# A change to a kernel

A Trainium2 kernel in Tile. Each change is traced through the code before it is run; then its result is given, and at the end why.

## The inputs

From the reference program:

~~~python
D_MODEL = 2048
BATCH = 1
SEQ = 256
DEPTH = 2
D_GROUP = D_MODEL // 2
HEAD_DIM = 128
N_MLSTM = D_GROUP // HEAD_DIM
RWKV_HEAD = 64
N_RWKV = D_GROUP // RWKV_HEAD
N_RET = D_GROUP // HEAD_DIM
N_GDN = D_GROUP // HEAD_DIM
RWKV_DECAY_RANK = max(32, int(round(1.8 * D_GROUP ** 0.5 / 32)) * 32)
RWKV_AAA_RANK = RWKV_DECAY_RANK
RWKV_GATE_RANK = max(32, int(round(0.6 * D_GROUP ** 0.8 / 32)) * 32)
CONV_WIDTH = 4
CHUNK = 64
D_FF = ((8 * D_MODEL + 767) // 768) * 256
ALPHA = (2 * DEPTH) ** 0.25
BETA = (8 * DEPTH) ** -0.25
LN_EPS = 1e-5
RWKV_LN_EPS = 64e-5
ROPE_BASE = 10000.0
RET_GAMMA_BASE = 5.0
A_SIZES = (D_GROUP, D_GROUP, D_GROUP, D_GROUP, N_MLSTM, N_MLSTM)
B_SIZES = (D_GROUP, D_GROUP, D_GROUP, RWKV_DECAY_RANK, RWKV_AAA_RANK, RWKV_GATE_RANK)
C_SIZES = (D_GROUP, D_GROUP, D_GROUP, D_GROUP)
D_SIZES = (D_GROUP, D_GROUP, D_GROUP, D_GROUP, N_GDN, N_GDN)
A_COLS = sum(A_SIZES)
B_COLS = sum(B_SIZES)
C_COLS = sum(C_SIZES)
D_COLS = sum(D_SIZES)
~~~

The reference program's inputs, by name, type and shape:

~~~text
x: float32 [1, 256, 2048]
c: float32 [1, 2048]
positions: int32 [1, 256]
ada_w: float32 [2, 2, 2048, 6144]
ada_b: float32 [2, 2, 6144]
ln_g: float32 [2, 2, 2048]
ln_b: float32 [2, 2, 2048]
ab_w_in: float32 [1, 2048, 7472]
ab_w_out: float32 [1, 2048, 2048]
mlstm_conv_w: float32 [1, 4, 2048]
mlstm_gate_b: float32 [1, 16]
mlstm_norm_g: float32 [1, 1024]
rwkv_mu: float32 [1, 3360]
rwkv_w0: float32 [1, 1024]
rwkv_w2: float32 [1, 64, 1024]
rwkv_a0: float32 [1, 1024]
rwkv_a2: float32 [1, 64, 1024]
rwkv_g2: float32 [1, 160, 1024]
rwkv_k_k: float32 [1, 1024]
rwkv_k_a: float32 [1, 1024]
rwkv_r_k: float32 [1, 1024]
rwkv_ln_g: float32 [1, 1024]
rwkv_ln_b: float32 [1, 1024]
cd_w_in: float32 [1, 2048, 8208]
cd_w_out: float32 [1, 2048, 2048]
ret_norm_g: float32 [1, 1024]
gdn_conv_w: float32 [1, 4, 3072]
gdn_a_log: float32 [1, 8]
gdn_dt_bias: float32 [1, 8]
gdn_norm_g: float32 [1, 1024]
ffn_w_gate: float32 [2, 2048, 5632]
ffn_w_up: float32 [2, 2048, 5632]
ffn_w_down: float32 [2, 5632, 2048]
~~~

## The kernel

This version passes the check below. Parts that the changes do not touch are left out, as marked.

~~~python
import math
from contextlib import ExitStack
import numpy as np
import concourse.bass as bass
from concourse import mybir
F32 = mybir.dt.float32
F32R = mybir.dt.float32r
I32 = mybir.dt.int32
AF = mybir.ActivationFunctionType
ALU = mybir.AluOpType
AX = mybir.AxisListType
PSUM = bass.MemoryType.PSUM
DRAM = bass.MemoryType.DRAM
P = 128
T = 256
NT = T // P
D = 2048
KT = D // P
KG = D // 512
DFF = 5632
NFB = DFF // 512
THIRDS = (4, 4, 3)
ALPHA = 4.0 ** 0.25
LN_EPS = 1e-5
DH = 128
DECAY = -math.exp(-0.5)
LEVELS = (2, 4, 8, 16, 32, 64)
COLS = {}
_n = 0
for _name, _w in [("c", 16), ("lng", 64), ("lnb", 64), ("mu_r", 8), ("mu_k", 8), ("mu_v", 8), ("mu_w", 1),
                  ("mu_a", 1), ("mu_g", 1), ("a0", 8), ("k_k", 8), ("k_a", 8), ("r_k", 8), ("rlng", 8),
                  ("rlnb", 8), ("mconv", 64), ("mng", 8), ("gconv", 96), ("retng", 8), ("gdng", 8)]:
    COLS[_name] = (_n, _w)
    _n += _w
NCOLS = _n
CONS = {}
_n = 0
for _name, _w in [("ident", 128), ("cum", 256), ("tr", 128), ("ones", 128), ("sl", 128), ("m2", 128), ("m2t", 128),
                  ("lev", 64 * len(LEVELS)), ("bones", 128), ("hsel", 2), ("freq", 64)]:
    CONS[_name] = (_n, _w)
    _n += _w
NCONS = _n
def constants():
    i = np.arange(P)
    c = np.zeros((P, NCONS), np.float32)
    def put(name, a):
        o, w = CONS[name]
        c[:, o:o + w] = a
    u, t = i[:, None], i[None, :]
    put("ident", np.eye(P))
    after = ((u > 63) & (u <= t)).astype(np.float64) - ((u <= 63) & (u > t))
    before = ((u > 63) & (u < t)).astype(np.float64) - ((u <= 63) & (u >= t))
    put("cum", DECAY * np.concatenate([after, before], 1))
    put("tr", u <= t)
    put("ones", 1.0)
    put("sl", u > t)
    put("m2", (u // 2 == t // 2) & (t <= u))
    put("m2t", (u // 2 == t // 2) & (u <= t))
    lev = []
    for b in LEVELS:
        j = np.arange(64)
        s = (j // b) * 2 * b + j % b
        lev.append((u // (2 * b) == s[None] // (2 * b)) & (u % (2 * b) >= b))
    put("lev", np.concatenate(lev, 1))
    put("bones", u // 64 == t // 64)
    put("hsel", u // 64 == np.arange(2)[None])
    put("freq", (10000.0 ** (-np.arange(64) / 64.0)).astype(np.float32)[None])
    s, t = i[:, None].astype(np.float64), np.arange(T)[None].astype(np.float64)
    ret = np.zeros((8, P, 384), np.float32)
    for h in range(8):
        lg = np.log1p(-np.exp2(-5.0 - h))
        e = np.where(t >= s, np.exp(lg * np.maximum(t - s, 0.0)), 0.0) * DH ** -0.5
        ret[h] = np.concatenate([e, e[:, :P]], 1)
    return c, ret
def blocks(w, columns):
    out = []
    for cols in columns:
        sub = w[:, cols]
        out.append(sub.reshape(-1, 4, P, len(cols)).transpose(0, 2, 1, 3).reshape(-1, P, 4 * len(cols)))
    return np.ascontiguousarray(np.concatenate(out, 0))
def span(a, n):
    return list(range(a, a + n))
def lay_out(x, c, positions, ada_w, ada_b, ln_g, ln_b, ab_w_in, ab_w_out, mlstm_conv_w, mlstm_gate_b, mlstm_norm_g,
# ... lines 84 to 88 left out
    f["x"] = x2
    f["xt"] = np.ascontiguousarray(x2.reshape(T, KT, P).transpose(2, 1, 0)).reshape(P, KT * T)
    f["pos"] = np.ascontiguousarray(positions[0].reshape(NT, P).T)
    cols = np.zeros((P, NCOLS), np.float32)
    def put(name, a):
        o, w = COLS[name]
        cols[:, o:o + w] = a
    def col(v):
        return v.reshape(-1, P).T
    put("c", col(c[0]))
    put("lng", np.concatenate([col(ln_g[l, s]) for l in range(2) for s in range(2)], 1))
    put("lnb", np.concatenate([col(ln_b[l, s]) for l in range(2) for s in range(2)], 1))
    mu = rwkv_mu[0]
    put("mu_r", col(mu[:1024]))
    put("mu_k", col(mu[1024:2048]))
    put("mu_v", col(mu[2048:3072]))
    lr = mu[3072:]
    cols[:64, COLS["mu_w"][0]] = lr[:64]
    cols[:64, COLS["mu_a"][0]] = lr[64:128]
    cols[64:96, COLS["mu_a"][0]] = lr[256:288]
    cols[:, COLS["mu_g"][0]] = lr[128:256]
    for name, a in [("a0", rwkv_a0), ("k_k", rwkv_k_k), ("k_a", rwkv_k_a), ("r_k", rwkv_r_k), ("rlng", rwkv_ln_g),
                    ("rlnb", rwkv_ln_b), ("mng", mlstm_norm_g), ("retng", ret_norm_g), ("gdng", gdn_norm_g)]:
        put(name, col(a[0]))
    put("mconv", mlstm_conv_w[0].reshape(4, 16, P).transpose(2, 1, 0).reshape(P, 64))
    put("gconv", gdn_conv_w[0].reshape(4, 24, P).transpose(2, 1, 0).reshape(P, 96))
    f["cols"] = cols
    f["rows"] = np.concatenate([mlstm_gate_b[0], gdn_a_log[0], gdn_dt_bias[0]])[None]
    f["lnrow"] = np.ascontiguousarray(np.stack([ln_g.reshape(4, D), ln_b.reshape(4, D)], 1).reshape(8, D))
    f["cons"], f["ret"] = constants()
    w = ada_w.reshape(4, D, 3 * D)
    pieces = [span(512 * g, 512) + span(D + 512 * g, 512) for g in range(4)] + [span(2 * D + 1024 * g, 1024) for g in range(2)]
    order = np.array(sum(pieces, []))
    a = w[:, :, order].reshape(4, 8, 2, P, 6, 1024).transpose(0, 4, 1, 3, 2, 5)
    f["ada"] = np.ascontiguousarray(a).reshape(4 * 6 * 8, P, 2048)
    f["adab"] = np.ascontiguousarray(ada_b.reshape(4, 3 * D)[:, order].reshape(24, 1024))
    b0 = 4112
    w = ab_w_in[0]
    low = span(b0 + 3072, 128) + span(b0 + 3328, 32) + span(b0 + 3200, 128) + span(4096, 16)
    f["w_low"] = blocks(w, [low])
    tiles = sum([span(b0 + 1024 * j + 128 * c, 128) for c in range(8) for j in range(3)], [])
    bl = [tiles[512 * i:512 * i + 512] for i in range(6)]
    for g in range(2):
        bl += [span(1024 * j + 512 * g, 512) for j in (0, 1, 3, 2)]
    f["w_ab"] = blocks(w, bl)
    w = cd_w_in[0]
    f["w_z0"] = blocks(w, [span(8192, 16) + span(7168, 256)])
    f["w_z1"] = blocks(w, [span(7168 + 256, 256)])
    bl = [span(4096 + 1024 * j, 512) for j in range(3)]
    bl += [span(4096 + 1024 * j + 512, 512) for j in range(3)] + [span(7168 + 512, 512)]
    for g in range(2):
        bl += [span(1024 * j + 512 * g, 512) for j in (0, 1, 3, 2)]
    f["w_cd"] = blocks(w, bl)
    for name, w in (("o_ab", ab_w_out[0]), ("o_cd", cd_w_out[0])):
        f[name] = np.concatenate([blocks(w[r:r + 1024], [span(512 * n, 512) for n in range(4)]) for r in (1024, 0)], 0)
    gu, dn = [], []
    for l in range(2):
        for j in range(NFB):
            gu += [blocks(ffn_w_gate[l], [span(512 * j, 512)]), blocks(ffn_w_up[l], [span(512 * j, 512)])]
        k0 = 0
        for n in THIRDS:
            dn.append(blocks(ffn_w_down[l][512 * k0:512 * (k0 + n)], [span(512 * j, 512) for j in range(4)]))
            k0 += n
    f["gu"] = np.concatenate(gu, 0)
    f["dn"] = np.concatenate(dn, 0)
    f["lw"] = np.concatenate([rwkv_w2[0], rwkv_w0], 0)
    f["la"] = np.concatenate([rwkv_a2[0], rwkv_g2[0][128:]], 0)
    f["lg"] = np.ascontiguousarray(rwkv_g2[0][:128])
    return f
class Trunk:
    def __init__(self, tc, ins, out, stack):
        self.tc, self.nc, self.ins, self.out = tc, tc.nc, ins, out
        def pool(name, bufs, **kw):
            return stack.enter_context(tc.tile_pool(name=name, bufs=bufs, **kw))
        self.fix = pool("fix", 1)
        self.raw_p = pool("raw", 3)
        self.split_p = pool("split", 3)
        self.h_p = pool("hp", 4)
        self.a_p = pool("ap", 5)
        self.y_p = pool("yp", 3)
        self.acc_p = pool("accp", 1)
        self.mix = pool("mix", 1)
        self.ps_g = pool("psg", 4, space=PSUM)
        self.ps_m = pool("psm", 4, space=PSUM)
        self.dram = pool("scratch", 1, space=DRAM)
        self.n = 0
    def name(self, s):
        self.n += 1
        return f"{s}_{self.n}"
    def bank(self, gemm=False):
        if gemm:
            return self.ps_g.tile([P, 512], F32, tag="g", name=self.name("g"))
        return self.ps_m.tile([P, 512], F32, tag="m", name=self.name("m"))
    def a8(self, shape, dt=F32):
        return self.a_p.tile(shape, dt, tag="a", name=self.name("a"))
    def y8(self, shape):
        return self.y_p.tile(shape, F32, tag="y", name=self.name("y"))
    def q4(self, shape):
        return self.mix.tile(shape, F32, tag="q4", bufs=5, name=self.name("q"))
    def t2(self, shape):
        return self.mix.tile(shape, F32, tag="t2", bufs=4, name=self.name("t"))
    def t1(self, shape):
        return self.mix.tile(shape, F32, tag="t1", bufs=5, name=self.name("s"))
    def own(self, shape, tag, bufs):
        return self.mix.tile(shape, F32, tag=tag, bufs=bufs, name=self.name(tag))
    def tiny(self, shape, tag="tiny", bufs=12):
        return self.mix.tile(shape, F32, tag=tag, bufs=bufs, name=self.name("v"))
    def col(self, name, i=0, rows=P, base=0):
        o, w = COLS[name]
        return self.cols[base:base + rows, o + i:o + i + 1]
    def con(self, name, rows=P):
        o, w = CONS[name]
        return self.cons[:rows, o:o + w]
    def setup(self):
        nc, fix = self.nc, self.fix
        self.cols = fix.tile([P, NCOLS], F32, name="cols_sb")
        nc.sync.dma_start(self.cols[:], self.ins["cols"])
        self.cons = fix.tile([P, NCONS], F32, name="cons_sb")
        nc.sync.dma_start(self.cons[:], self.ins["cons"])
        self.ident = self.con("ident")
        self.sc = fix.tile([P, 16], F32, name="silu_c")
        o = COLS["c"][0]
        nc.scalar.activation(self.sc[:], self.cols[:, o:o + 16], AF.Silu)
        o = COLS["mu_r"][0]
        self.keep = fix.tile([P, 27], F32, name="one_less_mu")
        nc.vector.tensor_scalar(self.keep[:], self.cols[:, o:o + 27], -1.0, 1.0, ALU.mult, ALU.add)
        self.nkk = fix.tile([P, 16], F32, name="minus_kk")
        nc.vector.tensor_scalar(self.nkk[:, 0:8], self.cols[:, COLS["k_k"][0]:COLS["k_k"][0] + 8], -1.0, None, ALU.mult)
        nc.vector.tensor_scalar(self.nkk[:, 8:16], self.cols[:, COLS["k_a"][0]:COLS["k_a"][0] + 8], -1.0, 1.0, ALU.mult, ALU.add)
        self.rows = fix.tile([P, 32], F32, name="rows_sb")
        nc.sync.dma_start(self.rows[:], self.ins["rows"].to_broadcast([P, 32]))
        self.sh = fix.tile([P, 32], F32, name="shift_scale")
        self.ab = fix.tile([P, 32], F32, name="affine")
        self.ada_next = 0
        self.ada_acc = None
    def ada(self, count):
        for _ in range(count):
            if self.ada_next < 192:
                self.ada_unit(self.ada_next)
                self.ada_next += 1
    def ada_unit(self, u):
        nc = self.nc
        piece, i = divmod(u, 8)
        sub, pc = divmod(piece, 6)
        if i == 0:
            self.ada_acc = self.acc_p.tile([P, 1024], F32, tag="acc", name=self.name("acc"))
            nc.gpsimd.memset(self.ada_acc[:], 0.0)
            nc.sync.dma_start(self.ada_acc[0:1, :], self.ins["adab"][piece:piece + 1, :])
            if pc == 4:
                self.gate = self.y8([P, D])
        acc = self.ada_acc
        w = self.raw(self.ins["ada"][u])
        for j in range(2):
            k = 2 * i + j
            nc.vector.scalar_tensor_tensor(acc[:], w[:, 1024 * j:1024 * j + 1024], self.sc[:, k:k + 1], acc[:], ALU.mult, ALU.add)
        if i < 7:
            return
        ones = self.con("ones")
        if pc < 4:
            b = self.bank()
            for j in range(8):
                nc.tensor.matmul(b[:, j:j + 1], acc[:, P * j:P * j + P], ones[:, 0:1], start=True, stop=True)
            s = slice(4 * pc, 4 * pc + 4)
            sh, a = self.sh, self.ab
            nc.vector.tensor_copy(sh[:, s], b[:, 0:4])
            sc = a[:, 4 * pc:4 * pc + 4]
            nc.vector.tensor_scalar(sc, b[:, 4:8], 1.0, None, ALU.add)
            bi = a[:, 16 + 4 * pc:16 + 4 * pc + 4]
            if sub == 0:
                nc.vector.tensor_copy(bi, sh[:, s])
            else:
                og, ob = COLS["lng"][0] + 16 * (sub - 1) + 4 * pc, COLS["lnb"][0] + 16 * (sub - 1) + 4 * pc
                nc.vector.tensor_tensor(bi, self.cols[:, ob:ob + 4], sc, ALU.mult)
                nc.vector.tensor_tensor(bi, bi, sh[:, s], ALU.add)
                nc.vector.tensor_tensor(sc, self.cols[:, og:og + 4], sc, ALU.mult)
        else:
            for j in range(2):
                b = self.bank()
                nc.tensor.matmul(b[:], ones, acc[:, 512 * j:512 * j + 512], start=True, stop=True)
                o = 1024 * (pc - 4) + 512 * j
                nc.vector.tensor_scalar(self.gate[:, o:o + 512], b[:], 1.0, None, ALU.add)
    def raw(self, src):
        w = self.raw_p.tile([P, 2048], F32, tag="raw", name=self.name("raw"))
        self.nc.sync.dma_start(w[:, :src.shape[-1]], src)
        return w
    def split(self, src, n):
        nc = self.nc
        with self.tc.high_priority(offset=2000):
            w = self.raw(src)
            parts = []
            for i in range(2):
                hi = self.split_p.tile([P, 1024], F32R, tag="hi", name=self.name("hi"))
                lo = self.split_p.tile([P, 1024], F32R, tag="lo", name=self.name("lo"))
                ws = w[:, 2 * n * i:2 * n * (i + 1)]
                nc.scalar.activation(hi[:, :2 * n], ws, AF.Copy)
                nc.vector.tensor_tensor(lo[:, :2 * n], ws, hi[:, :2 * n], ALU.subtract)
                parts.append((hi, lo))
        return parts
    def unit(self, src, n, act, banks, start, stop):
        parts = self.split(src, n)
        mm = self.nc.tensor.matmul
        for i in range(2):
            hi, lo = parts[i]
            for t in range(NT):
                ts = slice(P * t, P * t + P)
                for j in range(2):
                    k = 2 * i + j
                    ah, al = act[:, 0, k, ts], act[:, 1, k, ts]
                    wh, wl = hi[:, n * j:n * j + n], lo[:, n * j:n * j + n]
                    o = banks[t][:, :n]
                    first = start and k == 0
                    mm(o, ah, wh, start=first, stop=False)
                    mm(o, ah, wl, start=False, stop=False)
                    mm(o, al, wh, start=False, stop=stop and k == 3)
    def product(self, srcs, n, acts, ada=0.0):
        banks = [self.bank(True) for _ in range(NT)]
        m = len(srcs)
        for i, s in enumerate(srcs):
            self.unit(s, n, acts[i], banks, i == 0, i == m - 1)
            self.fill(ada)
        return banks
    def fill(self, rate):
        self.ada_credit = getattr(self, "ada_credit", 0.0) + rate
        while self.ada_credit >= 0.999 and self.ada_next < self.ada_limit:
            self.ada(1)
            self.ada_credit -= 1.0
    def scaled_into(self, act, k, src, scale):
        self.nc.scalar.activation(act[:, 0, k, :], src, AF.Copy, scale=scale)
        self.nc.vector.scalar_tensor_tensor(act[:, 1, k, :], src, scale, act[:, 0, k, :], ALU.mult, ALU.subtract)
    def into(self, act, ts, src, k=None):
        nc = self.nc
        nc.vector.tensor_copy(act[:, 0, k, ts], src)
        nc.vector.tensor_tensor(act[:, 1, k, ts], src, act[:, 0, k, ts], ALU.subtract)
    def first_h(self, g):
        nc = self.nc
        act = self.h_p.tile([P, 2, 4, T], F32R, tag="h", name=self.name("h"))
        for k2 in range(2):
            h32 = self.t2([P, 2, T])
            x = self.t2([P, 2, T])
            o = (4 * g + 2 * k2) * T
            nc.sync.dma_start(x[:], self.ins["xt"][:, o:o + 2 * T].rearrange("p (k t) -> p k t", k=2))
            for j in range(2):
                k = 4 * g + 2 * k2 + j
                nc.scalar.activation(h32[:, j, :], x[:, j, :], AF.Identity, bias=self.ab[:, 16 + k:17 + k], scale=self.ab[:, k:k + 1])
            self.into(act, slice(0, T), h32[:], slice(2 * k2, 2 * k2 + 2))
        return act
# ... lines 335 to 339 left out
        for _ in range(3):
# ... lines 341 to 359 left out
    def x_block(self, xsrc, t, n):
        xb = self.t2([P, 512])
        self.nc.sync.dma_start(xb[:], xsrc[P * t:P * t + P, 512 * n:512 * n + 512])
        return xb
    def first_sum(self, y, banks, n):
        for t in range(NT):
            self.nc.scalar.activation(y[t][:, 512 * n:512 * n + 512], banks[t][:], AF.Copy)
    def next_sum(self, y, banks, n):
        for t in range(NT):
            o = y[t][:, 512 * n:512 * n + 512]
            self.nc.vector.tensor_tensor(o, banks[t][:], o, ALU.add)
# ... lines 371 to 385 left out
    def norm(self, y, stats, sub):
        nc, v = self.nc, self.nc.vector
        last = sub == 3
        acts = None if last else [self.h_p.tile([P, 2, 4, T], F32R, tag="h", name=self.name("h")) for _ in range(KG)]
# ... lines 390 to 411 left out
        dst = self.out if last else self.dram.tile([T, D], F32, name=self.name("x"))
# ... lines 413 to 425 left out
    def ffn(self, l, x, h):
        nc, sub = self.nc, 2 * l + 1
        gu, dn = self.ins["gu"], self.ins["dn"]
        self.ada_limit = 48 * sub + 48 + 32
        rate = 48.0 / 88 if l == 0 else 16.0 / 64
        y = [self.y8([P, D]) for _ in range(NT)]
        stats = [self.tiny([P, 24], "st", 2) for _ in range(NT)]
        j0 = d0 = 0
        for third, m in enumerate(THIRDS):
            a = []
            for j in range(j0, j0 + m):
                u0 = (l * NFB + j) * 8
                banks = self.product([gu[u0 + i] for i in range(4)], 512, h, rate)
                gs = self.q4([P, NT, 512])
                for t in range(NT):
                    nc.scalar.activation(gs[:, t, :], banks[t][:], AF.Silu)
                banks = self.product([gu[u0 + 4 + i] for i in range(4)], 512, h, rate)
                act = self.a8([P, 2, 4, T], F32R)
                for t in range(NT):
                    nc.vector.tensor_tensor(gs[:, t, :], banks[t][:], gs[:, t, :], ALU.mult)
                    b = self.bank()
                    for k in range(4):
                        nc.tensor.transpose(b[:, P * k:P * k + P], gs[:, t, P * k:P * k + P], self.ident)
                    ts = slice(P * t, P * t + P)
                    bv = b[:].rearrange("p (k t) -> p k t", k=4)
                    nc.scalar.activation(act[:, 0, :, ts], bv, AF.Copy)
                    nc.vector.tensor_tensor(act[:, 1, :, ts], bv, act[:, 0, :, ts], ALU.subtract)
                a.append(act)
            for n in range(4):
                u0 = l * 44 + d0 + n * m
                banks = self.product([dn[u0 + i] for i in range(m)], 512, a, 0.0)
                if third == 0:
                    self.first_sum(y, banks, n)
                elif third == 1:
                    self.next_sum(y, banks, n)
                    self.residual(y, x, n)
                else:
                    self.last_sum(y, banks, n, stats)
            j0 += m
            d0 += 4 * m
        return self.norm(y, stats, sub)
# ... lines 467 to 496 left out
    def keep_upper(self, x, dims, strict):
        self.nc.gpsimd.affine_select(x, x, pattern=[[0, n] for n in dims] + [[1, P]], compare_op=ALU.is_gt if strict else ALU.is_ge,
                                     fill=0.0, base=0, channel_multiplier=-1)
    def unit_diagonal(self, x, n):
        self.nc.gpsimd.affine_select(x, x, pattern=[[0, n], [1, P]], compare_op=ALU.not_equal, fill=1.0, base=0, channel_multiplier=-1)
    def shifted(self, out, src, mu, rows=P):
        o = COLS[mu[0]][0] + mu[1] - COLS["mu_r"][0]
        self.nc.scalar.activation(out, src, AF.Copy, scale=self.keep[:rows, o:o + 1])
        self.nc.vector.scalar_tensor_tensor(out[:, 1:T], src[:, 0:T - 1], self.col(*mu, rows=rows), out[:, 1:T], ALU.mult, ALU.add)
    def rwkv_low(self, banks):
        nc = self.nc
        z = self.q4([P, NT, 288])
        self.g16 = self.fix.tile([P, NT, 16], F32, name="gates")
        for t in range(NT):
            nc.scalar.activation(z[:, t, :], banks[t][:, 0:288], AF.Copy)
            nc.vector.tensor_tensor(self.g16[:, t, :], banks[t][:, 288:304], self.rows[:, 0:16], ALU.add)
        lr = self.q4([P, 3, T])
        self.lr = lr
        b = [self.bank(), self.bank()]
        for t in range(NT):
            nc.tensor.transpose(b[0][:64, P * t:P * t + P], z[:, t, 0:64], self.ident)
            nc.tensor.transpose(b[0][:96, T + P * t:T + P * t + P], z[:, t, 64:160], self.ident)
            nc.tensor.transpose(b[1][:, P * t:P * t + P], z[:, t, 160:288], self.ident)
        self.shifted(lr[:64, 0, :], b[0][:64, 0:T], ("mu_w", 0), 64)
        self.shifted(lr[:96, 1, :], b[0][:96, T:2 * T], ("mu_a", 0), 96)
        self.shifted(lr[:, 2, :], b[1][:, 0:T], ("mu_g", 0))
        nc.vector.memset(lr[64:65, 0, :], 1.0)
        nc.scalar.activation(lr[:64, 0, :], lr[:64, 0, :], AF.Tanh)
        nc.scalar.activation(lr[64:96, 1, :], lr[64:96, 1, :], AF.Sigmoid)
        nc.scalar.activation(lr[:, 2, :], lr[:, 2, :], AF.Sigmoid)
    def rwkv_tiles(self, banks, block):
        nc = self.nc
        zt = []
        for t in range(NT):
            z = self.own([P, 512], "zt", 2)
            nc.scalar.activation(z[:], banks[t][:], AF.Copy)
            zt.append(z)
        for i in range(0, 4, 2):
            b = self.bank()
            for j in range(2):
                for t in range(NT):
                    nc.tensor.transpose(b[:, T * j + P * t:T * j + P * t + P], zt[t][:, P * (i + j):P * (i + j) + P], self.ident)
            for j in range(2):
                c, what = divmod(4 * block + i + j, 3)
                m = self.own([P, T], "z", 4)
                self.shifted(m[:], b[:, T * j:T * j + T], (("mu_r", "mu_k", "mu_v")[what], c))
                self.rkv[c, what] = m
    def rwkv_batch(self, i):
        nc = self.nc
        w = self.q4([P, 3, T])
        s = slice(T * i, T * i + T)
        nc.sync.dma_start(w[:65, 0, :], self.ins["lw"][:, s])
        nc.sync.dma_start(w[:96, 1, :], self.ins["la"][:, s])
        nc.sync.dma_start(w[:, 2, :], self.ins["lg"][:, s])
        b = self.bank()
        for t in range(NT):
            nc.tensor.matmul(b[:, T * t:T * t + T], self.lr[:65, 0, P * t:P * t + P], w[:65, 0, :], start=True, stop=True)
        sg = self.t2([P, NT, T])
        nc.scalar.activation(sg[:], b[:].rearrange("p (t c) -> p t c", t=NT), AF.Sigmoid)
        arbk = self.y8([P, 2, 2, 2, 256])
        return dict(i=i, w=w, sg=sg, ar=arbk[:, 0].rearrange("p c t (x s) -> p c t x s", x=2),
                    bk=arbk[:, 1].rearrange("p c x (t s) -> p c x t s", t=2), vb=self.q4([P, 2, 2, T]), bkt=self.t2([P, 2, 2, P]),
                    rho=self.tiny([P, NT, 4], "rho", 2), scol=self.tiny([P, 2], "scol", 2))
# ... lines 560 to 605 left out
    def rwkv_heads(self, B):
# ... lines 607 to 627 left out
        V = B["vb"][:, 0]
        yb = self.bank()
        s0 = None
# ... lines 631 to 676 left out
        for c in range(2):
            for t in range(NT):
                nc.tensor.transpose(b[:, T * c + P * t:T * c + P * t + P], yn[:, t, P * c:P * c + P], self.ident)
        gb = self.bank()
        for c in range(2):
            cc = 2 * B["i"] + c
            o = self.t1([P, T])
            nc.scalar.activation(o[:], b[:, T * c:T * c + T], AF.Identity, bias=self.col("rlnb", cc), scale=self.col("rlng", cc))
            v.tensor_tensor(o[:], o[:], B["vb"][:, 1, c, :], ALU.add)
            g = gb[:, T * c:T * c + T]
            mm(g, B["w"][:, 2, P * c:P * c + P], self.lr[:, 2, :], start=True, stop=False)
            mm(g, B["w"][64:96, 1, P * c:P * c + P], self.lr[64:96, 1, :], start=False, stop=True)
            v.tensor_tensor(o[:], g, o[:], ALU.mult)
            self.into(self.yT[2 + cc // 4], slice(0, T), o[:], cc % 4)
    def rwkv(self, h, rate):
        self.rkv = {}
        w = self.ins["w_low"]
        self.rwkv_low(self.product([w[i] for i in range(KG)], 304, h, rate))
        w = self.ins["w_ab"]
        B = None
        c = 0
        for blk in range(6):
            self.rwkv_tiles(self.product([w[4 * blk + i] for i in range(KG)], 512, h, rate), blk)
            while c < 8 and 3 * c + 2 < 4 * blk + 4:
                if c % 2 == 0:
                    B = self.rwkv_batch(c // 2)
                self.rwkv_front(B, c)
                if c % 2:
                    if c // 2 % 2 == 0:
                        self.yT[2 + c // 4] = self.a8([P, 2, 4, T], F32R)
                    self.rwkv_heads(B)
                c += 1
    def conv(self, banks, outs, wname, tile0):
        nc, v = self.nc, self.nc.vector
        zt = []
        for t in range(NT):
            z = self.own([P, 512], "zt", 2)
            nc.scalar.activation(z[:], banks[t][:], AF.Copy)
            zt.append(z)
        for i in range(0, 4, 2):
            b = self.bank()
            for j in range(2):
                for t in range(NT):
                    nc.tensor.transpose(b[:, T * j + P * t:T * j + P * t + P], zt[t][:, P * (i + j):P * (i + j) + P], self.ident)
            for j in range(2):
                z = b[:, T * j:T * j + T]
                c = 4 * (tile0 + i + j)
                o = self.t1([P, T])
                nc.scalar.activation(o[:], z, AF.Copy, scale=self.col(wname, c + 3))
                for d in (1, 2, 3):
                    v.scalar_tensor_tensor(o[:, d:T], z[:, 0:T - d], self.col(wname, c + 3 - d), o[:, d:T], ALU.mult, ALU.add)
                out = outs[i + j]
                nc.scalar.activation(out, o[:] if len(out.shape) == 2 else o[:].rearrange("p (t s) -> p t s", t=NT), AF.Silu)
    def heads_out(self, src, act, gname, tile0):
        nc = self.nc
        for i in range(0, 4, 2):
            b = self.bank()
            for j in range(2):
                for t in range(NT):
                    nc.tensor.transpose(b[:, T * j + P * t:T * j + P * t + P], src[:, t, P * (i + j):P * (i + j) + P], self.ident)
            for j in range(2):
                self.scaled_into(act, i + j, b[:, T * j:T * j + T], self.col(gname, tile0 + i + j))
    def mlstm_gates(self):
        nc, v, fix = self.nc, self.nc.vector, self.fix
        f = self.g16[:, :, 8:16]
        self.lf = fix.tile([P, NT, 8], F32, name="log_f")
        sp = self.tiny([P, NT, 8])
        self.softplus_neg(sp[:], f, [P, NT, 8])
        v.tensor_scalar(self.lf[:], f, 0.0, None, ALU.min)
        v.tensor_tensor(self.lf[:], self.lf[:], sp[:], ALU.subtract)
        b = self.bank()
        for t in range(NT):
            nc.tensor.transpose(b[:8, P * t:P * t + P], self.g16[:, t, 0:8], self.ident)
            nc.tensor.transpose(b[:8, T + P * t:T + P * t + P], self.lf[:, t, :], self.ident)
        it = self.t1([8, T])
        v.tensor_copy(it[:], b[:8, 0:T])
        m = self.t1([8, T])
        v.tensor_tensor_scan(m[:], b[:8, T:2 * T], it[:], 0.0, ALU.add, ALU.max)
        self.mneg = fix.tile([8, T], F32, name="minus_m")
        v.tensor_scalar(self.mneg[:], m[:], -1.0, None, ALU.mult)
        b = self.bank()
        for t in range(NT):
            nc.tensor.transpose(b[:, 8 * t:8 * t + 8], self.mneg[:, P * t:P * t + P], self.ident[:8, :8])
        self.emn = fix.tile([P, NT, 8], F32, name="exp_minus_m")
        nc.scalar.activation(self.emn[:], b[:, 0:16].rearrange("p (t h) -> p t h", t=NT), AF.Exp)
    def mlstm_weights(self, h):
# ... lines 763 to 767 left out
        L = self.t1([P, NT, P])
# ... lines 769 to 777 left out
        E = self.t2([P, 3, P])
# ... lines 779 to 787 left out
    def mlstm_group(self, g, w, h, rate):
        nc, v = self.nc, self.nc.vector
        mm = nc.tensor.matmul
        def product(i):
            u = 4 * (6 + 4 * g + i)
            return self.product([w[u + j] for j in range(KG)], 512, h, rate)
        qt, kt = self.q4([P, 4, T]), self.q4([P, 4, T])
        self.conv(product(0), [qt[:, j, :] for j in range(4)], "mconv", 4 * g)
        self.conv(product(1), [kt[:, j, :] for j in range(4)], "mconv", 8 + 4 * g)
        so = self.q4([P, NT, 512])
        for t, b in enumerate(product(2)):
            nc.scalar.activation(so[:, t, :], b[:], AF.Sigmoid)
        va = self.q4([P, NT, 4, P + 1])
        nc.gpsimd.memset(va[:, :, :, P:P + 1], 1.0)
        for t, b in enumerate(product(3)):
            nc.scalar.activation(va[:, t, :, 0:P], b[:].rearrange("p (h d) -> p h d", h=4), AF.Copy)
        nm = self.q4([P, NT, 4, P + 1])
        st = self.tiny([P, NT, 4, 2], "mv", 2)
        for j in range(4):
            E = self.mlstm_weights(4 * g + j)
            b = self.scores(qt[:, j, :], kt[:, j, :])
            v.scalar_tensor_tensor(E[:], b[:, 0:384].rearrange("p (a t) -> p a t", a=3), DH ** -0.5, E[:], ALU.mult, ALU.mult)
            b = self.bank()
            n = P + 1
            mm(b[:, 0:n], E[:, 0, :], va[:, 0, j, :], start=True, stop=True)
            mm(b[:, n:2 * n], E[:, 1, :], va[:, 0, j, :], start=True, stop=False)
            mm(b[:, n:2 * n], E[:, 2, :], va[:, 1, j, :], start=False, stop=True)
            nc.scalar.activation(nm[:, :, j, :], b[:, 0:2 * n].rearrange("p (t d) -> p t d", t=NT), AF.Copy)
            for t in range(NT):
                s6 = self.tiny([P, 6])
                v.bn_stats(s6[:], nm[:, t, j, 0:P])
                v.bn_aggr(st[:, t, j, :], s6[:])
        hs = slice(4 * g, 4 * g + 4)
        r, x, s, mb = (self.tiny([P, NT, 4]) for _ in range(4))
        v.scalar_tensor_tensor(r[:], nm[:, :, :, P], -1.0, nm[:, :, :, P], ALU.mult, ALU.max)
        v.tensor_tensor(r[:], r[:], self.emn[:, :, hs], ALU.max)
        v.reciprocal(r[:], r[:])
        v.tensor_tensor(x[:], r[:], r[:], ALU.mult)
        v.tensor_tensor(x[:], x[:], st[:, :, :, 1], ALU.mult)
        v.tensor_scalar(x[:], x[:], LN_EPS, None, ALU.add)
        self.rsqrt(s[:], x[:], [P, NT, 4])
        v.tensor_tensor(s[:], s[:], r[:], ALU.mult)
        for t in range(NT):
            for j in range(4):
                v.tensor_scalar(nm[:, t, j, 0:P], nm[:, t, j, 0:P], st[:, t, j, 0:1], s[:, t, j:j + 1], ALU.subtract, ALU.mult)
            v.tensor_tensor(so[:, t, :].rearrange("p (h d) -> p h d", h=4), nm[:, t, :, 0:P],
                            so[:, t, :].rearrange("p (h d) -> p h d", h=4), ALU.mult)
        self.yT[g] = self.a8([P, 2, 4, T], F32R)
        self.heads_out(so, self.yT[g], "mng", 4 * g)
    def gdn_gates(self, banks):
        nc, v, fix = self.nc, self.nc.vector, self.fix
        shape = [P, NT, 8]
        self.beta = fix.tile(shape, F32, name="beta")
        self.gl = fix.tile(shape, F32, name="log_alpha")
# ... lines 842 to 856 left out
        self.egc = fix.tile([P, 3, 8], F32, name="exp_sums")
        nc.scalar.activation(self.egc[:], b[:, 0:24].rearrange("p (t h) -> p t h", t=3), AF.Exp)
    def gdn_group(self, g, product, rest):
# ... lines 860 to 898 left out
        for t in range(NT):
            gb = self.bank()
            for j in range(4):
                L = self.own([P, P], "L", 2)
# ... lines 903 to 923 left out
        S = None
        for t in range(NT):
# ... lines 926 to 947 left out
            else:
# ... lines 949 to 953 left out
                S = self.t2([P, 4, P])
# ... lines 955 to 972 left out
    def rotations(self):
        nc, v = self.nc, self.nc.vector
        pi = self.fix.tile([P, NT], I32, name="positions")
        nc.sync.dma_start(pi[:], self.ins["pos"])
        pf = self.fix.tile([P, NT], F32, name="positions_f")
        v.tensor_copy(pf[:], pi[:])
        self.cos = self.fix.tile([P, NT, 64], F32, name="cos")
        self.sin = self.fix.tile([P, NT, 64], F32, name="sin")
        a, k = self.t1([P, NT, 64]), self.t1([P, NT, 64])
        for t in range(NT):
            v.tensor_scalar(a[:, t, :], self.con("freq"), pf[:, t:t + 1], None, ALU.mult)
        magic = 1.5 * 2.0 ** 23
        v.tensor_scalar(k[:], a[:], 1.0 / (2.0 * math.pi), magic, ALU.mult, ALU.add)
# ... lines 986 to 995 left out
        nc.scalar.activation(self.cos[:], a[:], AF.Sin)
    def rotated(self, banks):
        nc, v = self.nc, self.nc.vector
        rt = []
        for t in range(NT):
            z = banks[t][:].rearrange("p (h x d) -> p h x d", h=4, x=2)
            r = self.own([P, 4, 2, 64], "zt", 2)
            cs = self.cos[:, t, :].unsqueeze(1).to_broadcast([P, 4, 64])
            sn = self.sin[:, t, :].unsqueeze(1).to_broadcast([P, 4, 64])
            u, w = self.t1([P, 4, 64]), self.t1([P, 4, 64])
            v.tensor_tensor(r[:, :, 0, :], z[:, :, 0, :], cs, ALU.mult)
            v.tensor_tensor(u[:], z[:, :, 1, :], sn, ALU.mult)
            v.tensor_tensor(r[:, :, 1, :], z[:, :, 0, :], sn, ALU.mult)
            v.tensor_tensor(w[:], z[:, :, 1, :], cs, ALU.mult)
            nc.gpsimd.tensor_tensor(r[:, :, 0, :], r[:, :, 0, :], u[:], ALU.subtract)
            nc.gpsimd.tensor_tensor(r[:, :, 1, :], r[:, :, 1, :], w[:], ALU.add)
            rt.append(r)
        out = self.q4([P, 4, T])
        for i in range(0, 4, 2):
            b = self.bank()
            for j in range(2):
                for t in range(NT):
                    nc.tensor.transpose(b[:, T * j + P * t:T * j + P * t + P], rt[t][:, i + j].rearrange("p x d -> p (x d)"), self.ident)
            nc.scalar.activation(out[:, i:i + 2, :], b[:].rearrange("p (j t) -> p j t", j=2), AF.Copy)
        return out
    def retention_group(self, g, product):
        nc, v = self.nc, self.nc.vector
        mm = nc.tensor.matmul
# ... lines 1024 to 1033 left out
        for j in range(4):
# ... lines 1035 to 1038 left out
            b = self.bank()
            d = slice(P * j, P * j + P)
            mm(b[:, 0:P], tab[:, 0:P], vv[:, 0, d], start=True, stop=True)
            mm(b[:, P:T], tab[:, P:T], vv[:, 0, d], start=True, stop=False)
            mm(b[:, P:T], tab[:, T:T + P], vv[:, 1, d], start=False, stop=True)
            nc.scalar.activation(o[:, :, j, :], b[:, 0:T].rearrange("p (t d) -> p t d", t=NT), AF.Copy)
            for t in range(NT):
                s6 = self.tiny([P, 6])
                v.bn_stats(s6[:], o[:, t, j, :])
                v.bn_aggr(mv[:, t, j, :], s6[:])
        x, s = self.tiny([P, NT, 4]), self.tiny([P, NT, 4])
        v.tensor_scalar(x[:], mv[:, :, :, 1], LN_EPS, None, ALU.add)
        self.rsqrt(s[:], x[:], [P, NT, 4])
        for t in range(NT):
            for j in range(4):
                v.tensor_scalar(o[:, t, j, :], o[:, t, j, :], mv[:, t, j, 0:1], s[:, t, j:j + 1], ALU.subtract, ALU.mult)
            v.tensor_tensor(sg[:, t, :].rearrange("p (h d) -> p h d", h=4), o[:, t],
                            sg[:, t, :].rearrange("p (h d) -> p h d", h=4), ALU.mult)
        self.yT[g] = self.a8([P, 2, 4, T], F32R)
        self.heads_out(sg, self.yT[g], "retng", 4 * g)
    def mixer_ab(self, h, rate):
        self.yT = {}
        self.rwkv(h, rate)
        self.mlstm_gates()
        for g in range(2):
            self.mlstm_group(g, self.ins["w_ab"], h, rate)
    def mixer_cd(self, h, rate):
        self.yT = {}
        w = self.ins["w_z0"]
        self.gdn_gates(self.product([w[i] for i in range(KG)], 272, h, rate))
        self.rotations()
        w = self.ins["w_cd"]
        at = [0]
        def product():
            u = at[0]
            at[0] += KG
            return self.product([w[u + i] for i in range(KG)], 512, h, rate)
        def z23():
            w = self.ins["w_z1"]
            for t, b in enumerate(self.product([w[i] for i in range(KG)], 256, h, rate)):
                self.nc.scalar.activation(self.sz[0][:, t, T:2 * T], b[:, 0:T], AF.Silu)
        def z47():
            self.sz.append(self.q4([P, NT, 512]))
            for t, b in enumerate(product()):
                self.nc.scalar.activation(self.sz[1][:, t, :], b[:], AF.Silu)
        self.gdn_group(0, product, z23)
        self.gdn_group(1, product, z47)
        for g in range(2):
            self.retention_group(g, product)
    def mix_out(self, w, x, sub):
        y = [self.y8([P, D]) for _ in range(NT)]
        stats = [self.tiny([P, 24], "st", 2) for _ in range(NT)]
        for half in range(2):
            acts = [self.yT[2], self.yT[3]] if half == 0 else [self.yT[0], self.yT[1]]
            for n in range(4):
                u = 8 * half + 2 * n
                banks = self.product([w[u], w[u + 1]], 512, acts, 0.0)
                if half == 0:
                    self.first_sum(y, banks, n)
                    self.residual(y, x, n)
                else:
                    self.last_sum(y, banks, n, stats)
        return self.norm(y, stats, sub)
def body(tc, ins, out):
    with ExitStack() as stack:
        k = Trunk(tc, ins, out, stack)
        k.setup()
        k.ada_limit = 32
        h = []
        for g in range(KG):
            k.ada(8)
            h.append(k.first_h(g))
        x = ins["x"]
        k.ada_limit = 80
        k.mixer_ab(h, 48.0 / 59)
        x, h = k.mix_out(ins["o_ab"], x, 0)
        x, h = k.ffn(0, x, h)
        k.ada_limit = 176
        k.mixer_cd(h, 48.0 / 64)
        x, h = k.mix_out(ins["o_cd"], x, 2)
        k.ffn(1, x, h)
OUT = "y_out"
def kernel(**inputs):
    import concourse.bacc as bacc
    import concourse.tile as tile
    from concourse.bass_utils import run_bass_kernel_spmd
    arrays = lay_out(**{k: np.asarray(v) for k, v in inputs.items()})
    nc = bacc.Bacc("TRN2", target_bir_lowering=False, num_devices=1)
    ins = {k: nc.dram_tensor(k, a.shape, mybir.dt.from_np(a.dtype), kind="ExternalInput").ap() for k, a in arrays.items()}
    out = nc.dram_tensor(OUT, (T, D), F32, kind="ExternalOutput").ap()
    with tile.TileContext(nc) as tc:
        body(tc, ins, out)
    r = run_bass_kernel_spmd(nc, [arrays], core_ids=[0])
    return r.results[0][OUT].reshape(1, T, D)
~~~

## The check

Each version is built for the chip and then run in the instruction-level simulator with its race detector on. The run must end, and the outputs must be finite and agree with the reference within bounds. A version can fail by a data race, a semaphore race, a deadlock, NaN or inf, wrong values, a read of memory that it has not written, or a refusal by the build. The simulator fills memory that was never written with NaN and refuses most reads of bytes that still belong to an earlier tile. Tile gives a tile its slot at its first write; tiles of one tag take their slots in the order in which the code first writes them, while other ready work may be reordered; a deadlock over slots is found when the kernel is built. The race detector takes semaphore waits and drains, with what follows from them, as order. Queue order serves between TensorE's matmuls and transposes, except in the row-tile case below; on another engine it does not order a compute instruction's write after an earlier compute instruction's read, whatever the distance. It also counts as data races, when nothing orders them, two engines on one PSUM bank and 32-partition quadrant, reads included; two matmuls from different row tiles of one tiling mode into one bank and quadrant; and two Pool instructions in which different Q7 cores both read or both write the same 16 partitions, the cores being counted from each operand's start partition. A wait on an engine's compute instruction covers its earlier compute instructions. Most reads of SBUF or PSUM bytes last written under another tensor's name are refused, padding included.

## Change 1, to the kernel above

~~~diff
--- before.py
+++ after.py
@@ -27,9 +27,9 @@
 LEVELS = (2, 4, 8, 16, 32, 64)
 COLS = {}
 _n = 0
-for _name, _w in [("c", 16), ("lng", 64), ("lnb", 64), ("mu_r", 8), ("mu_k", 8), ("mu_v", 8), ("mu_w", 1),
+for _name, _w in [("lng", 64), ("lnb", 64), ("mu_r", 8), ("mu_k", 8), ("mu_v", 8), ("mu_w", 1),
                   ("mu_a", 1), ("mu_g", 1), ("a0", 8), ("k_k", 8), ("k_a", 8), ("r_k", 8), ("rlng", 8),
-                  ("rlnb", 8), ("mconv", 64), ("mng", 8), ("gconv", 96), ("retng", 8), ("gdng", 8)]:
+                  ("rlnb", 8), ("mconv", 64), ("mng", 8), ("gconv", 96), ("retng", 8), ("gdng", 8), ("adab", 192)]:
     COLS[_name] = (_n, _w)
     _n += _w
 NCOLS = _n
@@ -95,7 +95,6 @@
         cols[:, o:o + w] = a
     def col(v):
         return v.reshape(-1, P).T
-    put("c", col(c[0]))
     put("lng", np.concatenate([col(ln_g[l, s]) for l in range(2) for s in range(2)], 1))
     put("lnb", np.concatenate([col(ln_b[l, s]) for l in range(2) for s in range(2)], 1))
     mu = rwkv_mu[0]
@@ -112,16 +111,16 @@
         put(name, col(a[0]))
     put("mconv", mlstm_conv_w[0].reshape(4, 16, P).transpose(2, 1, 0).reshape(P, 64))
     put("gconv", gdn_conv_w[0].reshape(4, 24, P).transpose(2, 1, 0).reshape(P, 96))
+    put("adab", ada_b.reshape(4, 3 * KT, P)[:, sum([span(4 * g, 4) + span(KT + 4 * g, 4) for g in range(KG)], []) + span(2 * KT, KT)]
+        .reshape(4 * 3 * KT, P).T)
     f["cols"] = cols
     f["rows"] = np.concatenate([mlstm_gate_b[0], gdn_a_log[0], gdn_dt_bias[0]])[None]
     f["lnrow"] = np.ascontiguousarray(np.stack([ln_g.reshape(4, D), ln_b.reshape(4, D)], 1).reshape(8, D))
     f["cons"], f["ret"] = constants()
-    w = ada_w.reshape(4, D, 3 * D)
-    pieces = [span(512 * g, 512) + span(D + 512 * g, 512) for g in range(4)] + [span(2 * D + 1024 * g, 1024) for g in range(2)]
-    order = np.array(sum(pieces, []))
-    a = w[:, :, order].reshape(4, 8, 2, P, 6, 1024).transpose(0, 4, 1, 3, 2, 5)
-    f["ada"] = np.ascontiguousarray(a).reshape(4 * 6 * 8, P, 2048)
-    f["adab"] = np.ascontiguousarray(ada_b.reshape(4, 3 * D)[:, order].reshape(24, 1024))
+    tiles = sum([span(4 * g, 4) + span(KT + 4 * g, 4) for g in range(KG)], []) + span(2 * KT, KT)
+    w = ada_w.reshape(4, D, 3 * KT, P)[:, :, tiles, :]
+    f["ada"] = np.ascontiguousarray(w.transpose(0, 2, 3, 1)).reshape(4 * 3 * KT, P, D)
+    f["crow"] = np.ascontiguousarray(c)
     b0 = 4112
     w = ab_w_in[0]
     low = span(b0 + 3072, 128) + span(b0 + 3328, 32) + span(b0 + 3200, 128) + span(4096, 16)
@@ -166,7 +165,6 @@
         self.h_p = pool("hp", 4)
         self.a_p = pool("ap", 5)
         self.y_p = pool("yp", 3)
-        self.acc_p = pool("accp", 1)
         self.mix = pool("mix", 1)
         self.ps_g = pool("psg", 4, space=PSUM)
         self.ps_m = pool("psm", 4, space=PSUM)
@@ -206,9 +204,9 @@
         self.cons = fix.tile([P, NCONS], F32, name="cons_sb")
         nc.sync.dma_start(self.cons[:], self.ins["cons"])
         self.ident = self.con("ident")
-        self.sc = fix.tile([P, 16], F32, name="silu_c")
-        o = COLS["c"][0]
-        nc.scalar.activation(self.sc[:], self.cols[:, o:o + 16], AF.Silu)
+        self.sc = fix.tile([P, D], F32, name="silu_c")
+        nc.sync.dma_start(self.sc[:], self.ins["crow"].to_broadcast([P, D]))
+        nc.scalar.activation(self.sc[:], self.sc[:], AF.Silu)
         o = COLS["mu_r"][0]
         self.keep = fix.tile([P, 27], F32, name="one_less_mu")
         nc.vector.tensor_scalar(self.keep[:], self.cols[:, o:o + 27], -1.0, 1.0, ALU.mult, ALU.add)
@@ -219,61 +217,58 @@
         nc.sync.dma_start(self.rows[:], self.ins["rows"].to_broadcast([P, 32]))
         self.sh = fix.tile([P, 32], F32, name="shift_scale")
         self.ab = fix.tile([P, 32], F32, name="affine")
+        self.mod = fix.tile([P, 48], F32, name="modulation")
         self.ada_next = 0
-        self.ada_acc = None
-    def ada(self, count):
+    def ada(self, count, deep=False):
         for _ in range(count):
             if self.ada_next < 192:
-                self.ada_unit(self.ada_next)
+                self.ada_unit(self.ada_next, deep)
                 self.ada_next += 1
-    def ada_unit(self, u):
-        nc = self.nc
-        piece, i = divmod(u, 8)
-        sub, pc = divmod(piece, 6)
-        if i == 0:
-            self.ada_acc = self.acc_p.tile([P, 1024], F32, tag="acc", name=self.name("acc"))
-            nc.gpsimd.memset(self.ada_acc[:], 0.0)
-            nc.sync.dma_start(self.ada_acc[0:1, :], self.ins["adab"][piece:piece + 1, :])
-            if pc == 4:
-                self.gate = self.y8([P, D])
-        acc = self.ada_acc
-        w = self.raw(self.ins["ada"][u])
-        for j in range(2):
-            k = 2 * i + j
-            nc.vector.scalar_tensor_tensor(acc[:], w[:, 1024 * j:1024 * j + 1024], self.sc[:, k:k + 1], acc[:], ALU.mult, ALU.add)
-        if i < 7:
+    def ada_unit(self, u, deep):
+        nc, v = self.nc, self.nc.vector
+        sub, i = divmod(u, 48)
+        src = self.ins["ada"][u]
+        if deep and i % 2:
+            w = self.a8([P, D])
+            nc.sync.dma_start(w[:], src)
+        else:
+            w = self.raw(src)
+        m = self.mod
+        v.scalar_tensor_tensor(w[:], w[:], 1.0, self.sc[:], ALU.mult, ALU.mult, accum_out=m[:, i:i + 1])
+        ob = COLS["adab"][0] + 48 * sub
+        if i < 32:
+            if i % 8 < 7:
+                return
+            g = i // 8
+            s = slice(4 * g, 4 * g + 4)
+            sh, sc, bi = self.sh[:, s], self.ab[:, s], self.ab[:, 16 + 4 * g:20 + 4 * g]
+            v.tensor_tensor(sh, m[:, i - 7:i - 3], self.cols[:, ob + i - 7:ob + i - 3], ALU.add)
+            v.scalar_tensor_tensor(sc, m[:, i - 3:i + 1], 1.0, self.cols[:, ob + i - 3:ob + i + 1], ALU.add, ALU.add)
+            if sub == 0:
+                v.tensor_copy(bi, sh)
+            else:
+                og, ol = COLS["lng"][0] + 16 * (sub - 1) + 4 * g, COLS["lnb"][0] + 16 * (sub - 1) + 4 * g
+                v.tensor_tensor(bi, self.cols[:, ol:ol + 4], sc, ALU.mult)
+                v.tensor_tensor(bi, bi, sh, ALU.add)
+                v.tensor_tensor(sc, self.cols[:, og:og + 4], sc, ALU.mult)
             return
-        ones = self.con("ones")
-        if pc < 4:
+        if i == 32:
+            self.gate = self.y8([P, D])
+        if i % 4 == 3:
+            g1 = self.tiny([P, 4])
+            v.scalar_tensor_tensor(g1[:], m[:, i - 3:i + 1], 1.0, self.cols[:, ob + i - 3:ob + i + 1], ALU.add, ALU.add)
             b = self.bank()
-            for j in range(8):
-                nc.tensor.matmul(b[:, j:j + 1], acc[:, P * j:P * j + P], ones[:, 0:1], start=True, stop=True)
-            s = slice(4 * pc, 4 * pc + 4)
-            sh, a = self.sh, self.ab
-            nc.vector.tensor_copy(sh[:, s], b[:, 0:4])
-            sc = a[:, 4 * pc:4 * pc + 4]
-            nc.vector.tensor_scalar(sc, b[:, 4:8], 1.0, None, ALU.add)
-            bi = a[:, 16 + 4 * pc:16 + 4 * pc + 4]
-            if sub == 0:
-                nc.vector.tensor_copy(bi, sh[:, s])
-            else:
-                og, ob = COLS["lng"][0] + 16 * (sub - 1) + 4 * pc, COLS["lnb"][0] + 16 * (sub - 1) + 4 * pc
-                nc.vector.tensor_tensor(bi, self.cols[:, ob:ob + 4], sc, ALU.mult)
-                nc.vector.tensor_tensor(bi, bi, sh[:, s], ALU.add)
-                nc.vector.tensor_tensor(sc, self.cols[:, og:og + 4], sc, ALU.mult)
-        else:
-            for j in range(2):
-                b = self.bank()
-                nc.tensor.matmul(b[:], ones, acc[:, 512 * j:512 * j + 512], start=True, stop=True)
-                o = 1024 * (pc - 4) + 512 * j
-                nc.vector.tensor_scalar(self.gate[:, o:o + 512], b[:], 1.0, None, ALU.add)
+            for j in range(4):
+                nc.tensor.matmul(b[:, P * j:P * j + P], g1[:, j:j + 1].to_broadcast([P, P]), self.ident, start=True, stop=True)
+            o = P * (i - 35)
+            nc.scalar.activation(self.gate[:, o:o + 512], b[:], AF.Copy)
     def raw(self, src):
         w = self.raw_p.tile([P, 2048], F32, tag="raw", name=self.name("raw"))
         self.nc.sync.dma_start(w[:, :src.shape[-1]], src)
         return w
-    def split(self, src, n):
+    def split(self, src, n, ahead=2000):
         nc = self.nc
-        with self.tc.high_priority(offset=2000):
+        with self.tc.high_priority(offset=ahead):
             w = self.raw(src)
             parts = []
             for i in range(2):
@@ -284,8 +279,8 @@
                 nc.vector.tensor_tensor(lo[:, :2 * n], ws, hi[:, :2 * n], ALU.subtract)
                 parts.append((hi, lo))
         return parts
-    def unit(self, src, n, act, banks, start, stop):
-        parts = self.split(src, n)
+    def unit(self, src, n, act, banks, start, stop, ahead=2000):
+        parts = self.split(src, n, ahead)
         mm = self.nc.tensor.matmul
         for i in range(2):
             hi, lo = parts[i]
@@ -688,15 +683,26 @@
             mm(g, B["w"][64:96, 1, P * c:P * c + P], self.lr[64:96, 1, :], start=False, stop=True)
             v.tensor_tensor(o[:], g, o[:], ALU.mult)
             self.into(self.yT[2 + cc // 4], slice(0, T), o[:], cc % 4)
-    def rwkv(self, h, rate):
+    def first_products(self):
+        w, low = self.ins["w_ab"], self.ins["w_low"]
+        srcs = [[low[i] for i in range(KG)]] + [[w[4 * b + i] for i in range(KG)] for b in range(3)]
+        banks = [[self.bank(p < 2) for _ in range(NT)] for p in range(4)]
+        h = []
+        for g in range(KG):
+            self.ada(8, True)
+            h.append(self.first_h(g))
+            for p in range(4):
+                self.unit(srcs[p][g], 304 if p == 0 else 512, h[g], banks[p], g == 0, g == KG - 1, 0)
+        return h, banks
+    def rwkv(self, h, rate, early):
         self.rkv = {}
-        w = self.ins["w_low"]
-        self.rwkv_low(self.product([w[i] for i in range(KG)], 304, h, rate))
+        self.rwkv_low(early[0])
         w = self.ins["w_ab"]
         B = None
         c = 0
         for blk in range(6):
-            self.rwkv_tiles(self.product([w[4 * blk + i] for i in range(KG)], 512, h, rate), blk)
+            banks = early[1 + blk] if blk < 3 else self.product([w[4 * blk + i] for i in range(KG)], 512, h, rate)
+            self.rwkv_tiles(banks, blk)
             while c < 8 and 3 * c + 2 < 4 * blk + 4:
                 if c % 2 == 0:
                     B = self.rwkv_batch(c // 2)
@@ -1056,9 +1062,9 @@
                             sg[:, t, :].rearrange("p (h d) -> p h d", h=4), ALU.mult)
         self.yT[g] = self.a8([P, 2, 4, T], F32R)
         self.heads_out(sg, self.yT[g], "retng", 4 * g)
-    def mixer_ab(self, h, rate):
+    def mixer_ab(self, h, rate, early):
         self.yT = {}
-        self.rwkv(h, rate)
+        self.rwkv(h, rate, early)
         self.mlstm_gates()
         for g in range(2):
             self.mlstm_group(g, self.ins["w_ab"], h, rate)
@@ -1104,13 +1110,10 @@
         k = Trunk(tc, ins, out, stack)
         k.setup()
         k.ada_limit = 32
-        h = []
-        for g in range(KG):
-            k.ada(8)
-            h.append(k.first_h(g))
+        h, early = k.first_products()
         x = ins["x"]
         k.ada_limit = 80
-        k.mixer_ab(h, 48.0 / 59)
+        k.mixer_ab(h, 48.0 / 43, early)
         x, h = k.mix_out(ins["o_ab"], x, 0)
         x, h = k.ffn(0, x, h)
         k.ada_limit = 176
@@ -1123,7 +1126,7 @@
     import concourse.tile as tile
     from concourse.bass_utils import run_bass_kernel_spmd
     arrays = lay_out(**{k: np.asarray(v) for k, v in inputs.items()})
-    nc = bacc.Bacc("TRN2", target_bir_lowering=False, num_devices=1)
+    nc = bacc.Bacc("TRN2", target_bir_lowering=False, num_devices=1, dynamic_dma_scratch_size=1024)
     ins = {k: nc.dram_tensor(k, a.shape, mybir.dt.from_np(a.dtype), kind="ExternalInput").ap() for k, a in arrays.items()}
     out = nc.dram_tensor(OUT, (T, D), F32, kind="ExternalOutput").ap()
     with tile.TileContext(nc) as tc:
~~~

### Trace

1. The diff, hunk by hunk.
- `COLS`: drops `c` (16 columns), adds `adab` (192).
- `lay_out`: `ada` becomes 192 tiles `[P, D]`, one per 128 output columns; `adab` moves into `cols`; new input `crow`.
- `__init__`: pool `accp` removed.
- `setup`: `sc` grows to `[P, D]`, loaded by a broadcast DMA, Silu in place; new `mod` `[P, 48]`.
- `ada_unit`: one `scalar_tensor_tensor` with `accum_out` per unit; odd `deep` units use tag `a`; the gate is built by matmuls from a broadcast `g1` into a tag `m` bank.
- `split`, `unit`: parameter `ahead` for the priority.
- `first_products`: four products open together in eight PSUM tiles, tags `g` and `m`.
- `rwkv`, `mixer_ab`, `body`: consume `early`; rate 48/43.
- `kernel`: DMA scratch set to 1024.

2. Do layout and indices agree? `tiles` lists, for each g, four shift tiles `4g..4g+3` and four scale tiles `16+4g..`, then 16 gate tiles: 48 in all. `w` is `[4, D, 48, P]`, and `transpose(0, 2, 3, 1)` gives `[sub, tile, p, d]`. Unit u = 48·sub + i therefore holds, on partition p, the weight column of output p of tile i, and the sum over the free axis against `sc` is the modulation value. `adab` uses the same order, at column `48*sub + i`. At i = 7, `sh` reads `m[:, 0:4]` and `sc` reads `m[:, 4:8]`. At i = 31 they read `24:28` and `28:32`, with g = 3. Units i-7..i wrote those columns of `mod` just before. The indices match.

3. The gate. At i = 35, `g1` is `m[:, 32:36] + 1 + bias`. The matmul gives `out[r, n] = sum_k g1[k, j] * ident[k, n] = g1[n, j]`, the gate as a row on every partition. `o = P * (i - 35)` is 0, 512, 1024, 1536 for i = 35, 39, 43, 47, which covers all 2048 columns. The four matmuls each have `start=True, stop=True` on disjoint columns of one bank. The Trainium skill, "PSUM — Partial Sum Buffer", states that a first matmul clears written-bits and not data, so the earlier columns survive.

4. Operand legality. `g1[:, j:j + 1].to_broadcast([P, P])` is an fp32 SBUF stationary operand with 128 partitions and a free step of 0. On whether a zero step is accepted there, the Trainium skill does not say. The `accum_out` instruction has two SBUF inputs, both starting at partition 0, and an fp32 `[P, 1]` accumulator. Which operation the accumulator applies for this instruction is not settled by the code. Both points stay open as a possible refusal or a later wrong value. ScalarE writing `gate` from PSUM is legal.

5. SBUF space per partition. `sc` goes from 64 to 8192 bytes (+8128), `cols` gains 176 × 4 = 704, `mod` adds 192, and `accp` frees 4096: net +4928 bytes. The scratch, 16 KiB by default, drops to 1024 bytes and frees 15360. A deep tile `[P, D]` fp32 is 8192 bytes, equal to the existing tag `a` shape `[P, 2, 4, T]` (2 × 4 × 256 × 4), so that pool does not grow. Space is not the fault.

6. Unit counts. Before the change `mixer_ab` ran 4 + 24 + 32 = 60 units at rate 48/59; the constant is one below the count, which leaves a margin. Now 16 units run in `first_products` without `fill`, leaving 12 + 32 = 44 at rate 48/43. The credit reaches 49.1, enough for units 32 to 79 before `mix_out`.

7. PSUM slots in `first_products`. The line `banks = [[self.bank(p < 2) for _ in range(NT)] for p in range(4)]` gives p = 0, 1 four tiles of tag `g` (pool `psg`, 4 slots) and p = 2, 3 four tiles of tag `m` (pool `psm`, 4 slots). On trip g = 0 every p runs `unit` with `start` true, so all eight tiles are first written and take all eight banks. Trips g = 1, 2 accumulate, and g = 3 stops. Does anything inside the loop need a further bank? The `ada` units there have i from 0 to 31 and return before `self.bank()`; `first_h` uses tags `h` and `t2` only. Tags `a`, `raw`, `hi`, `lo` are each freed by their own readers. The loop completes with all four `m` slots held by `early[2]` and `early[3]`.

8. Who frees an `m` slot? Only the readers of those tiles. `early[2]` is read in `rwkv_tiles(banks, 1)` and `early[3]` in `rwkv_tiles(banks, 2)`, by `nc.scalar.activation(z[:], banks[t][:], AF.Copy)` into `z = self.own([P, 512], "zt", 2)`. Tag `zt` has 2 slots, and tiles of one tag are first written in code order.

9. Run `rwkv` by hand.
- `rwkv_low(early[0])`: the copies into `z` and `g16` run and free two `g` banks. Then `b = [self.bank(), self.bank()]` are the fifth and sixth `m` tiles; their first transposes wait for a slot.
- blk 0: two `zt` tiles are written from `early[1]`, which takes both `zt` slots and frees the other `g` banks. Their only readers are the transposes into `b = self.bank()`, the seventh and eighth `m` tiles, which wait behind the fifth and sixth.
- blk 1: the copies out of `early[2]` write the third and fourth `zt` tiles. They need a `zt` slot, held by blk 0 until its transposes have run.

10. Can reordering of ready work break the chain? The copy of `early[2][0]` could be hoisted ahead of `rwkv_low`, but not ahead of the two `zt` writes of blk 0, since the tag order is fixed. With those two written, no `zt` slot is free. Each blk 0 `zt` tile is read by transposes for both i = 0 and i = 2, all into tag `m`. The four freed `g` banks do not help: `self.bank()` without `gemm` always draws from `ps_m`. The copies of `early[3]` come later still in the `zt` order. The cycle is closed: a new `m` tile waits on the release of `early[2]` or `early[3]`; that release waits on a `zt` slot; the `zt` slot waits on transposes into a new `m` tile. It holds on every schedule and uses printed lines only.

11. Remaining places. The removed `memset` and bias DMA touched only `acc`, which is gone; no other access leaned on them. `mod` is rewritten for each `sub` after reads by the same engine, and Tile tracks these as write-after-read dependencies on one tile. `sc` is written by the DMA under its own name before the in-place Silu. `rwkv_front`, `residual`, `norm` and part of `rwkv_heads` are left out, so their use of `gate` and of banks is not traced; all of it lies after the cycle.

12. Weighing. The slot cycle of steps 7 to 10 is certain, and a deadlock over slots is found when the kernel is built, so no simulated instruction and no value question is reached. The two open operands of step 4 could only come first as a refusal while instructions are traced, and the code gives no ground for one. The forecast is a deadlock reported by the build, at the first `m` bank of `rwkv_low`.

Verdict before the run: it deadlocks (chance of passing: 4 in 100).

### Result

The version deadlocked.

~~~text
DeadlockException: Deadlock detected!
Tile s0_339_1817 (needed by I-1818, InstMemset from kernel.py::654) is waiting for a slot of tag 's0' of pool 'mix' (bufs=1); all of that tag's slots are held by s0_236_1292.
Tile zt_170_924 (needed by I-925, InstActivation from kernel.py::527) is waiting for a slot of tag 'zt' of pool 'mix' (bufs=2); all of that tag's slots are held by zt_145_846, zt_146_848.
Tile m_143_828 (needed by I-830, InstMatmult from kernel.py::512) is waiting for a slot of tag 'm' of pool 'psm' (bufs=4); all of that tag's slots are held by m_5_105, m_6_106, m_7_107, m_8_108.
Tile g_529_2792 (needed by I-2804, InstMatmult from kernel.py::295) is waiting for a slot of tag 'g' of pool 'psg' (bufs=4); all of that tag's slots are held by g_360_1923, g_361_1924, g_414_2160, g_415_2161.
Tile hi_541_2840 (needed by I-2842, InstActivation from kernel.py::278) is waiting for a slot of tag 'hi' of pool 'split' (bufs=3); all of that tag's slots are held by hi_532_2796, hi_534_2800, hi_539_2836.
Tile raw_557_2950 (needed by I-2951, InstDMACopy from kernel.py::267) is waiting for a slot of tag 'raw' of pool 'raw' (bufs=3); all of that tag's slots are held by raw_538_2834, raw_544_2871, raw_552_2916.
If the tiles on a line above must be live at the same time, raise bufs= for their tag or give some of them another tag.
  line 1132, in kernel: with tile.TileContext(nc) as tc:
~~~

## Trying a fix

Steps 8 to 10 found it: `m_143_828` is `rwkv_low`'s first new bank, `m_5_105` to `m_8_108` are `early[2]` and `early[3]`, and `zt_170_924` waits on block 0's `zt_145_846`, `zt_146_848`. A repair must give the two blocks' evacuation copies their own SBUF slots.

~~~diff
--- before.py
+++ after.py
@@ -524,5 +524,5 @@
         zt = []
         for t in range(NT):
-            z = self.own([P, 512], "zt", 2)
+            z = self.own([P, 512], "early", 4) if block in (1, 2) else self.own([P, 512], "zt", 2)
             nc.scalar.activation(z[:], banks[t][:], AF.Copy)
             zt.append(z)
~~~

Blocks 1 and 2 make four copies into four slots of their own, so they need neither `zt` nor a new `m` bank, and all four `m` banks come free. The slots cost 8192 bytes per partition; the change itself freed 15360 - 4928 = 10432, so 2240 remain. The main risk is what the deadlock hid: the `accum_out` operation and the zero-step stationary operand of trace step 4. A pass is likely. Chance of passing: 83 in 100.

The patched version passed the check.

The run confirms the cycle and the cure: four copies with slots of their own free the `m` banks, and all four products stay open together. That the repair "must give" them own slots is too strong: leaving block 2 out of `first_products` would also leave two `m` slots, though that was not run. The patch takes 8192 bytes per partition; the space total rests on step 5's scratch figure. The patched version was not run on a chip.

## Why change 1 failed

The rule comes from the code's slot counts and the message: a held PSUM tile returns its slot only after its readers have run, so where unread tiles hold every slot of a tag, the readers of at least one of them must have a path to completion that does not need a new tile of that tag. In the earlier kernel the same `rwkv_tiles` lines were safe because `product` accumulated only in `self.bank(True)` tiles, so an unread product held no `m` slot.

On a chip. The build stops while the instructions are being ordered, so no program exists and nothing reaches a chip.

The trace in hindsight. Steps 7 to 10 decided it, and they hold.

The open doubts of step 4 are settled for the build and the simulator: the patched version keeps the broadcast `g1` operand and the `accum_out` sum unchanged, and it passed. The pass also agrees with steps 2, 3 and 6. Step 5 rested on reading `dynamic_dma_scratch_size=1024` as bytes per partition, which no printed line of the kernel states; the patched version, with 8192 bytes more, was not refused for space. Step 11 left `rwkv_front`, `residual`, `norm` and part of `rwkv_heads` untraced; the pass showed no fault there. Its words "all of it lies after the cycle" do not fit the code order: the first `rwkv_front` call (`c = 0`, since 2 < 4) stands in block 0, before block 1's copies. The cycle does not need it, because `rwkv_low`'s banks already wait.

To carry over. When a change keeps live tiles in all slots of a tag that later code also draws from, follow each held tile to the last reader that frees it. Check that for at least one of them the readers can run, with their inputs written and slots free for their outputs, without first needing a new tile of the held tag; then repeat the check with the slots that this frees.
